# A change to a kernel

A Trainium2 kernel in Tile. Each change is traced through the code before it is run; then its result is given, and at the end why.

## The inputs

From the reference program:

~~~python
D_MODEL = 1024
BATCH = 1
SEQ = 256
DEPTH = 1
CHUNK = 64
Q_BLOCK = 128
EPS = 1e-6
FOX_HEADS = 4
FOX_DIM = 128
GDN_HEADS = 4
GDN_DK = 128
GDN_DV = 128
GDN_CONV = 4
SB_HEADS = 4
SB_DIM = 128
MEM_TOKENS = 256
MEM_HEADS = 4
MEM_DIM = 128
D_FF = 2816
FFN_CONV = 3
N_BRANCH = 3
FOX_W = FOX_HEADS * FOX_DIM
GDN_KW = GDN_HEADS * GDN_DK
GDN_VW = GDN_HEADS * GDN_DV
SB_W = SB_HEADS * SB_DIM
MEM_W = MEM_HEADS * MEM_DIM
IN_SPLITS = (
    FOX_W, FOX_W, FOX_W, FOX_HEADS,
    GDN_KW, GDN_KW, GDN_VW, GDN_HEADS, GDN_HEADS, GDN_VW,
    SB_W, SB_W, SB_W,
    N_BRANCH * D_MODEL,
)
N_IN = sum(IN_SPLITS)
RET_WIDTH = D_MODEL // 2
RET_HEADS = 4
RET_HEAD_DIM = RET_WIDTH // RET_HEADS
CONV_WIDTH = D_MODEL - RET_WIDTH
CONV_GROUPS = 8
CONV_K = 3
MIX_WIDTH = RET_WIDTH + CONV_WIDTH
IN_COLS = 4 * RET_WIDTH + 3 * CONV_WIDTH
CHUNK_2 = 128
ROPE_BASE = 10000.0
N_GROUPS = 8
EXPERTS_PER_GROUP = 8
N_EXPERTS = N_GROUPS * EXPERTS_PER_GROUP
TOP_K = 2
MOE_BLOCK = 128
def setup_inputs(seed=0):
    out = dict(first_inputs(seed))
    for name, value in second_inputs(seed + 1).items():
        if name != "x":
            out[name + "_2"] = value
    return out
def setup_inputs(seed=0):
    import zlib
    import numpy as np
    out = dict(_drawn_inputs(seed))
    spreads = {}
    factors = {'fox_qnorm': 5.192,
     'fox_knorm': 7.632,
     'gdn_onorm': 3.56,
     'gate_bias': 8.0,
     'norm_xq': 8.0,
     'norm_mem': 8.0,
     'mq_norm': 8.0,
     'mk_norm': 8.0,
     'ffn_conv_b': 4.565,
     'ret_gn_w_2': 5.577,
     'norm2_w_2': 3.207,
     'router_g_b_2': 8.0,
     'router_e_b_2': 8.0,
     'final_norm_w_2': 2.845}
    for name, (base, spread) in spreads.items():
        noise = np.random.default_rng([zlib.crc32(name.encode()), seed]).standard_normal(out[name].shape)
        drawn = base * np.exp(spread * noise) if base else spread * noise
        out[name] = __import__('jax').numpy.asarray(drawn.astype(out[name].dtype))
    for name, factor in factors.items():
        out[name] = (out[name] * factor).astype(out[name].dtype)
    return out
~~~

## The kernel

This version passes the check below. Parts that the changes do not touch are left out, as marked.

~~~python
import math
from contextlib import ExitStack
import numpy as np
import concourse.bass as bass
import concourse.tile as tile
from concourse import mybir
from concourse._compat import with_exitstack
F32 = mybir.dt.float32
F32R = mybir.dt.float32r
I32 = mybir.dt.int32
BF16 = mybir.dt.bfloat16
AF = mybir.ActivationFunctionType
# ... lines 13 to 16 left out
P = 128
T = 256
D = 1024
NE = 64
CAP = 32
# ... lines 22 to 39 left out
def _const_tables():
# ... lines 41 to 83 left out
    for c in (c1, c2, c3):
        off, cols, o = {}, [], 0
        for k, v in c.items():
            v = np.asarray(v, dtype=f)
            v = np.broadcast_to(v, (128, v.shape[1]))
            off[k] = (o, v.shape[1])
            cols.append(v)
            o += v.shape[1]
        out.append((off, np.ascontiguousarray(np.concatenate(cols, 1))))
    return out
(C1O, C1V), (C2O, C2V), (C3O, C3V) = _const_tables()
# ... lines 95 to 97 left out
class _Engine:
# ... lines 99 to 101 left out
    def __getattr__(self, op):
        f = getattr(self._r, op)
        def call(*a, **k):
            r = f(*a, **k)
            if "dma" not in op:
                out = k.get("out", a[0] if a else None)
                n = 1
                for d in out.shape[1:]:
# ... lines 110 to 124 left out
class _Sched:
    STALL = "stall"
    def __init__(self):
        self.clk = {"PE": 0.0, "ACT": 0.0, "DVE": 0.0, "POOL": 0.0}
        self.active, self.cur, self.emitted, self.end = [], None, 0, 0.0
        self.fin, self.fin_t = {}, {}
# ... lines 131 to 146 left out
    def step(self, g):
        prev, e0, end0 = self.cur, self.emitted, self.end
# ... lines 149 to 155 left out
        if self.emitted > e0:
            g.ready = max(g.ready, self.end + 0.15)
        done = self.emitted > e0 or not alive
        self.cur, self.end = prev, end0
        return done
    def pump(self):
        for g in self.active[:]:
            for _ in range(4):
# ... lines 164 to 182 left out
    def done(self, name):
        self.fin[name] = self.fin.get(name, 0) + 1
        self.fin_t[name] = max(self.fin_t.get(name, 0.0), self.cur.ready if self.cur else 0.0)
    def wait(self, name, n=1):
        while self.fin.get(name, 0) < n:
# ... lines 188 to 195 left out
        self.tiles, self.per = tiles, per
# ... lines 197 to 209 left out
def kernel_body(ctx: ExitStack, tc: tile.TileContext, I: dict, out: bass.AP):
    nc = tc.nc
    sc = _Sched()
    ACT, DVE, POOL = _Engine(sc, "ACT", nc.scalar), _Engine(sc, "DVE", nc.vector), _Engine(sc, "POOL", nc.gpsimd)
    PE, SP = nc.tensor, nc.sync
    spawn, run, drain, done, wait, banks, STALL = sc.spawn, sc.run, sc.drain, sc.done, sc.wait, sc.banks, sc.STALL
    keep = ctx.enter_context(tc.tile_pool(name="keep", bufs=1))
    psum = ctx.enter_context(tc.tile_pool(name="psum", bufs=1, space=bass.MemoryType.PSUM))
    ctx.enter_context(tc.manual_schedule())
    def bank(tag, counted=True):
        if counted:
            sc.live[tag] += 1
            assert sc.live[tag] <= sc.cap[tag], tag
        return psum.tile([P, 512], F32, name="pb" + tag, tag=tag, bufs=sc.cap[tag])
    def free(*tags):
        for t in tags:
            sc.live[t] -= 1
            assert sc.live[t] >= 0, t
    def dump(name, ap):
        if DBG is not None and name in DBG:
            SP.dma_start(DBG[name], ap)
    def mm(o, l, r, start, stop):
        PE.matmul(o, l, r, start=start, stop=stop, skip_group_check=True)
        n = 1
        for d in r.shape[1:]:
            n *= d
        if r.dtype == F32R:
            sc.charge("PE", 0.00042 * n + 0.008 if n >= 256 else 0.21)
        else:
            sc.charge("PE", max(0.1, 0.00167 * n + 0.01))
    def tr(o, i, idt):
        PE.transpose(o, i, idt)
        sc.charge("PE", 0.11)
# ... lines 243 to 246 left out
    one = keep.tile([P, 1], F32, name="one")
    DVE.memset(one, 1.0)
    dmy = keep.tile([P, 1], F32, name="dmy")
# ... lines 250 to 253 left out
    def copy(o, i, **k):
        ACT.activation(o, i, AF.Copy, **k)
# ... lines 256 to 259 left out
    def split(hi, lo, src):
        copy(hi, src)
        yield
        DVE.tensor_sub(lo, src, hi.bitcast(F32))
    cst3 = keep.tile([P, C3V.shape[1]], F32, name="cst3")
    nc.scalar.dma_start(cst3[:, 0:P], I["cst3"][:, 0:P])
    table(AF.Exp)
    xres = keep.tile([P, 2, D], F32, name="xres", tag="xres")
    def load_x(c):
        s = slice(c * 256, (c + 1) * 256)
        SP.dma_start(xres[:, :, s], I["x"][0, :, s].rearrange("(i p) d -> p i d", p=P))
    pv = keep.tile([P, NPV], F32, name="pv")
    nc.scalar.dma_start(pv, I["pv"])
    rb = keep.tile([P, NRB], F32, name="rb")
    wsm = keep.tile([P, 8, 12], F32, name="wsm")
    def c3(name):
        o, w = C3O[name]
        return cst3[:, o:o + w]
    ident, ones = c3("ident"), c3("ones")
    def pvc(name, j=0, n=1):
        o = PV[name] + j
        return pv[:, o:o + n]
# ... lines 282 to 287 stand in the diff
    def add_ring(pool, n, name, at=0):
        ring[at:at] = [(pool, "%s%d" % (name, r)) for r in range(n)]
    def ring_tile(shape, name="raw"):
        slot = ring.pop(0)
        ring.append(slot)
        return slot[0].tile(shape, F32, name=name, tag=slot[1], bufs=1)
    rawp = ctx.enter_context(tc.tile_pool(name="rawp", bufs=1))
    add_ring(rawp, NRA, "ra")
    specs = []
    def add_chunk(w, r0, nr, c0, ncol, mode):
        specs.append((w[r0:r0 + nr, c0:c0 + ncol].rearrange("(k p) n -> p k n", p=P), nr // P, ncol, mode))
    hi_q, lo_q, pieces = {}, {}, {}
    st = {"hi": 0, "lo": 0, "pos": 0, "raw": None}
    between = {}
    def emit_hi():
        n = st["hi"]
        ap, a, b, mode = specs[n // 2]
        if n % 2 == 0:
            st["raw"] = ring_tile([P, a, b])
# ... lines 307 to 313 left out
            for f in between.pop(n // 2, []):
# ... lines 315 to 321 left out
        copy(hi, src)
        hi_q[n] = (src, hi, sh)
        st["hi"] += 1
    def emit_lo():
# ... lines 326 to 329 left out
        pieces[n] = (hi, lo, sc.clk["DVE"] + 0.15)
        st["lo"] += 1
    def get_piece(held=0):
# ... lines 333 to 336 left out
        sc.clk["PE"] = max(sc.clk["PE"], t)
# ... lines 338 to 392 left out
    wsp = ctx.enter_context(ExitStack())
    xpool = ctx.enter_context(tc.tile_pool(name="xpool", bufs=1, side="right"))
    small = ctx.enter_context(tc.tile_pool(name="small", bufs=1, side="right"))
    wpool = wsp.enter_context(tc.tile_pool(name="wpool", bufs=1, side="right"))
    a1 = ExitStack()
    ap1 = a1.enter_context(tc.tile_pool(name="ap1", bufs=1, side="right"))
    cst1 = ap1.tile([P, C1V.shape[1]], F32, name="cst1")
    between[1] = [lambda: SP.dma_start(wsm, I["wsm"].rearrange("(k p) n -> p k n", p=P)),
                  lambda: SP.dma_start(cst3[:, P:], I["cst3"][:, P:]),
                  lambda: SP.dma_start(rb, I["rb"].to_broadcast([P, NRB]))]
    between[3] = [lambda: SP.dma_start(cst1, I["cst1"])]
# ... lines 404 to 406 left out
    def slot(tag, shape, name, dt):
        sc.live[tag] += 1
        assert sc.live[tag] <= sc.cap[tag], tag
        return ap1.tile(shape, dt, name=name, tag=tag, bufs=sc.cap[tag])
    def s4(shape, name, dt=F32):
        return slot("s4", shape, name, dt)
    def s2(shape, name, dt=F32):
        return slot("s2", shape, name, dt)
    def g2(name):
        return slot("g2", [P, 8, 64], name, F32)
    def new_x():
        return _X([xpool.tile([P, 8, T], F32R, name="xh", tag="xh"), xpool.tile([P, 8, T], F32R, name="xl", tag="xl")], 0)
# ... lines 419 to 422 left out
    def xt_steps(src, c, X, gname, ss):
        yield from banks(1)
        pb = bank("fg")
# ... lines 426 to 432 left out
        for d, k in enumerate(ks):
            if len(X.parts) == 1:
                DVE.tensor_scalar(X[0][:, k], pb[:, d * T:(d + 1) * T], pvc(gname, k), None, op0=ALU.mult)
            else:
                copy(X[0][:, k], pb[:, d * T:(d + 1) * T], scale=pvc(gname, k))
# ... lines 438 to 446 left out
    def rsqrt_ops(t, dst, src, scale):
        a, y, q = t[:, 0], t[:, 1], t[:, 2]
        DVE.tensor_scalar(a, src, scale, EPS, op0=ALU.mult, op1=ALU.add)
        E = POOL
        DVE.tensor_scalar(q.bitcast(I32), a.bitcast(I32), 1, None, op0=ALU.arith_shift_right)
        E.tensor_scalar(y.bitcast(I32), q.bitcast(I32), -1.0, float(0x5f3759df), op0=ALU.mult, op1=ALU.add)
        E.tensor_scalar(a, a, -0.5, None, op0=ALU.mult)
        for r in range(3):
# ... lines 455 to 457 left out
            E.tensor_mul(dst if r == 2 else y, q, y)
    def rsqrt_cols(t, dst, src, scale, cols):
        def each(f):
            for c in cols:
                f(*(v[:, c:c + 1] for v in (t[:, 0], t[:, 1], t[:, 2], dst, src)))
# ... lines 463 to 470 left out
    def rsqrt_steps(dst, src, scale, n):
        t = small.tile([P, 3, n], F32, name="rsq", tag="rsq%d" % n, bufs=4)
        rsqrt_ops(t, dst, src, scale)
        sc.lag(2.0)
        yield
    def rstd_steps(stt, name):
        ss, rstd, rstdB = stt
        s = small.tile([P, 2], F32, name="ssum", tag="ssum", bufs=2)
        DVE.tensor_reduce(s, ss, axis=AX.X, op=ALU.add)
        yield from rsqrt_steps(rstd, s, 1.0 / D, 2)
        yield
        if rstdB is not None:
            yield from banks(1)
            pb = bank("fg")
            for i in range(2):
                mm(pb[:, i * P:(i + 1) * P], rstd[:, i:i + 1].to_broadcast([P, P]), ident, True, True)
            yield
            copy(rstdB, pb[:, :T])
            free("fg")
            yield
        done(name)
# ... lines 492 to 496 left out
    def b2(rb_, n=2):
        return rb_[:, None, :].to_broadcast([P, n, T])
# ... lines 499 to 505 left out
    def tm_piece(pb, W, X, k0, K, first, last):
        while X.ready < k0 + K:
            yield STALL
        for i in range(2):
            for k in range(K):
                s = slice(i * P, (i + 1) * P)
# ... lines 512 to 520 left out
        pb = bank("mm")
# ... lines 522 to 528 left out
        yield from banks(2, "mm")
        pbs = [bank("mm"), bank("mm")]
        yield from need(X, 4)
        yield from tm_piece(pbs[0], get_piece(), X, 0, 4, True, False)
        yield
        W = get_piece()
        yield from tm_piece(pbs[1], get_piece(1), X, 0, 4, True, False)
        yield
        yield from need(X, 8)
        for c in range(2):
            yield from tm_piece(pbs[c], get_piece() if c else W, X, 4, 4, False, True)
            spawn(posts(c, pbs[c]))
            yield
    def chunk_tm(X, post):
        yield from banks(1, "mm")
        pb = bank("mm")
        for h in range(2):
            yield from tm_piece(pb, get_piece(), X, 4 * h, 4, h == 0, h == 1)
            if h == 1:
                spawn(post(pb))
# ... lines 549 to 554 stand in the diff
            emit_lo()
        elif c < 2:
            load_x(c)
        spawn(xt_steps(xres, c, X0, "norm_mix", None))
        drain()
    def rstd0_steps():
        for c in range(4):
            squares(xres, c, st0[0])
            yield
        yield from rstd_steps(st0, "rstd0")
    spawn(rstd0_steps())
    rstd, rstdB = st0[1], st0[2]
    t_ = {}
    def fmt(name, shape):
        if name not in t_:
            yield from banks(1, "s4")
            t_[name] = s4(shape, name)
    def norm_sums(srcs, pb):
        sqs = []
# ... lines 574 to 588 left out
    def norm_steps(items, inv, name):
        n = 8 * len(items)
        yield from banks(1)
        pb = bank("fg")
        yield from norm_sums([x for x, _, _ in items], pb)
# ... lines 594 to 597 left out
        for t, (x, gain, f) in enumerate(items):
            for p in range(2):
                yield from banks(1)
                pb = bank("fg")
                for q in range(4):
                    c = 8 * t + 4 * p + q
                    mm(pb[:, q * P:(q + 1) * P], r[:, c:c + 1].to_broadcast([P, P]), ident, True, True)
# ... lines 605 to 609 left out
        for _ in items:
            done(name)
    for n, w in (("gdn_conv", 48), ("gate_bias", 24)):
        DVE.tensor_scalar(pvc(n, 0, w), pvc(n, 0, w), 0.5, None, op0=ALU.mult)
# ... lines 614 to 616 left out
    def post_fm(name, c, pb):
        yield from wait("rstd0")
        if name != "gt":
            yield from fmt(name, [P, 4, T])
            dst = t_[name][:, 2 * c:2 * c + 2, :]
        src = r2(pb)
        if name in ("fq", "fk", "sk"):
            DVE.tensor_mul(dst, src, b2(rstdB))
            free("mm")
        elif name == "sq":
            DVE.scalar_tensor_tensor(dst, src, SC, b2(rstdB), op0=ALU.mult, op1=ALU.mult)
            free("mm")
        elif name == "gz":
            yield from banks(1, "s2")
            y = s2([P, 2, T], "zt")
            DVE.scalar_tensor_tensor(dst, src, 0.5, b2(rstdB), op0=ALU.mult, op1=ALU.mult)
            free("mm")
            yield
            act(y, dst, AF.Tanh)
            yield
            DVE.scalar_tensor_tensor(dst, y, 1.0, dst, op0=ALU.add, op1=ALU.mult)
            free("s2")
        elif name in ("gq", "gk", "gv"):
# ... lines 640 to 648 left out
            for d in range(2):
                copy(y[:, d], pad[:, d, 3:], scale=pvc("gdn_conv", 3 * 12 + ct + d))
# ... lines 651 to 658 left out
            act(dst, y, AF.Tanh)
            yield
            DVE.scalar_tensor_tensor(dst, dst, 1.0, y, op0=ALU.add, op1=ALU.mult)
# ... lines 662 to 672 left out
        done(name)
    def post_tm(name, c, pb):
        yield from wait("rstd0")
        yield from fmt(name, [P, 2, 512])
        dst = t_[name]
        for i in range(2):
            copy(dst[:, i, c * 256:(c + 1) * 256], pb[:, i * T:(i + 1) * T], scale=rstd[:, i:i + 1])
        free("mm")
        yield
        done(name)
    wsmr = []
    def smalls():
        yield from banks(1)
        pb = bank("fg")
# ... lines 687 to 707 left out
        def rbb(n):
            return rb[:, None, RB[n]:RB[n] + 4].to_broadcast([P, 2, 4])
# ... lines 710 to 720 left out
        DVE.tensor_scalar(bt, bt, 1.0, None, op0=ALU.add)
# ... lines 722 to 724 left out
        DVE.scalar_tensor_tensor(lf[:, :, 4:8], lf[:, :, 4:8], -1.0, ea[:, None, :].to_broadcast([P, 2, 4]),
# ... lines 726 to 728 left out
        done("smalls")
    def blocks(o, l, r, q0, q1):
        for q in range(q0, q1):
            for a in range(2):
                s = slice(a * 64, a * 64 + 64)
                mm(o[s, q * 64:(q + 1) * 64], l[s, q], r[s, q] if len(r.shape) == 3 else r[s], True, True)
    def gdn():
# ... lines 736 to 742 left out
        DVE.tensor_mul(rG, c1("triL")[:, None, :].to_broadcast([P, 8, 64]), g8[:, :, None].to_broadcast([P, 8, 64]))
# ... lines 744 to 758 left out
        DVE.tensor_sub(nd, r2(pg, 8), gcs[:, 0:8, None].to_broadcast([P, 8, 64]))
        free("fg", "fg")
        dT, dC = g2("dT"), nd
        DVE.tensor_add(dT, nd, c1("dmT")[:, None, :].to_broadcast([P, 8, 64]))
        DVE.tensor_sub(dC, c1("dm")[:, None, :].to_broadcast([P, 8, 64]), nd)
# ... lines 764 to 773 left out
        DVE.tensor_mul(dC, dC, be8[:, :, None].to_broadcast([P, 8, 64]))
# ... lines 775 to 781 left out
        for r, p in ((ck, pk), (cq, pq)):
            for i in range(2):
                for h in range(4):
                    for a in range(2):
                        s = slice(i * P + a * 64, i * P + a * 64 + 64)
                        c = slice((i * 4 + h) * 64, (i * 4 + h + 1) * 64)
# ... lines 788 to 793 left out
        eyeb = c1("eye")[:, None, :].to_broadcast([P, 8, 64])
        L1 = g2("Lm")
        DVE.tensor_mul(L1, L, c1("M1")[:, None, :].to_broadcast([P, 8, 64]))
# ... lines 797 to 800 left out
        done("aT")
        def lm(b):
            m = g2("Lm")
            POOL.tensor_mul(m, L, c1("M%d" % b)[:, None, :].to_broadcast([P, 8, 64]))
# ... lines 805 to 808 left out
        pb = bank("fg")
# ... lines 810 to 812 left out
        copy(rs(U), pb)
        free("fg")
        yield
        for b in (2, 4, 8, 16, 32):
# ... lines 817 to 825 left out
            copy(V[:, 4:8], r2(pb, 8)[:, 4:8])
# ... lines 827 to 853 left out
        for i in range(2):
            for h in range(4):
                for a in range(2):
                    s = slice(a * 64, a * 64 + 64)
# ... lines 858 to 860 left out
        for a in range(2):
            copy(wT[:, a].rearrange("p a b -> p (a b)"), pw[a])
        free("fg", "fg")
        yield
        for i in range(2):
            yield from banks(1)
            pb = bank("fg")
            for h in range(4):
                for a in range(2):
                    s = slice(a * 64, a * 64 + 64)
                    mm(pb[s, h * P:(h + 1) * P], U[s, i * 4 + h], vb[s, i, h * P:(h + 1) * P], True, True)
            yield
            copy(u[:, i], pb)
# ... lines 874 to 878 left out
        for n in range(4):
            i, a = divmod(n, 2)
            s = slice(a * 64, a * 64 + 64)
# ... lines 882 to 911 left out
            if n < 3:
                Sn = g2("St").rearrange("p a b -> p (a b)").rearrange("p (a b) -> p a b", a=4)
                if n:
                    DVE.tensor_mul(Sn, Sp, et[:, 16 + n * 4:20 + n * 4, None].to_broadcast([P, 4, P]))
# ... lines 916 to 924 left out
    def gdn_qg():
# ... lines 926 to 932 left out
        for i in range(2):
            yield from banks(2, "s2")
            rQ = s2([P, 4, P], "rQ")
            DVE.tensor_mul(rQ, c1("triB")[:, None, :].to_broadcast([P, 4, P]),
                           glog[:, i, 4:8, None].to_broadcast([P, 4, P]))
# ... lines 938 to 951 left out
        for i in range(2):
            for what in "kv":
# ... lines 954 to 959 left out
                for d, w in ((kbg, "be"), (ktl, "et")) if what == "k" else ((vb, "beta"),):
                    DVE.tensor_mul(r2(d[:, i], 4), r2(pb, 4), sm[w][:, i * 4:i * 4 + 4, None].to_broadcast([P, 4, P]))
                free("fg")
                yield
                done("tm")
# ... lines 965 to 969 left out
    def gdn_out(i, po):
# ... lines 971 to 977 left out
        on = sq
        DVE.tensor_mul(on, r2(po, 4), r[:, 1, :, None].to_broadcast([P, 4, P]))
# ... lines 980 to 982 left out
        pb = bank("fg")
# ... lines 984 to 994 left out
        if sc.fin.get("yb", 0) == 1:
            free("s4")
        yield
        done("yb")
    def softmax_tail(Sb, hs, nk, vt, y, qs, scale=None, vwait=None):
# ... lines 1000 to 1002 left out
        for pb, hh in Sb:
            n = len(hh)
            DVE.tensor_reduce(mx[:, hh[0]:hh[0] + n], r2(pb[:, :n * N], n), axis=AX.X, op=ALU.max, negate=True)
# ... lines 1006 to 1011 left out
        for pb, hh in Sb:
            yield from banks(1, "s2")
            pt = s2([P, len(hh), N], "pexp")
            for q, h in enumerate(hh):
# ... lines 1016 to 1018 left out
            Pb.append((pt, hh))
            yield
        DVE.reciprocal(sm[:, hs[0]:hs[0] + len(hs)], sm[:, hs[0]:hs[0] + len(hs)])
        for pt, hh in Pb:
            DVE.tensor_mul(pt, pt, sm[:, hh[0]:hh[0] + len(hh), None].to_broadcast([P, len(hh), N]))
# ... lines 1024 to 1027 left out
        per = 512 // (n * P)
        for k0 in range(0, nk, per):
# ... lines 1030 to 1032 left out
            for kt in range(k0, k0 + m):
                for pt, hh in Pb:
                    for q, h in enumerate(hh):
# ... lines 1036 to 1038 left out
            if k0 + m == nk:
                free(*["s2" for _ in Pb])
            yield from banks(1, "s2")
            t = s2([P, m * n, P], "pT")
            if k0 == 0:
                copy(rs(t), pb[:, :m * n * P])
# ... lines 1045 to 1068 left out
    def fox(i):
        lf, fq, fk = t_["logf"], t_["fq"], t_["fk"]
        N = (i + 1) * P
        per = 512 // N
# ... lines 1073 to 1075 left out
        for pb, hh in Sb:
            for q, h in enumerate(hh):
# ... lines 1078 to 1080 left out
                mm(o, lf[:, 0, h:h + 1].to_broadcast([P, P]), cst1[:, oT:oT + N], False, False)
                if i == 1:
                    mm(o[:, P:], lf[:, 1, h:h + 1].to_broadcast([P, P]), c1("ntri"), False, False)
                mm(o[:, i * P:], identr, mfoxr, False, True)
                yield
        yield from softmax_tail(Sb, [0, 1, 2, 3], i + 1, lambda: t_["fv"], "ya", slice(i * P, (i + 1) * P),
                                vwait=("fv", 2))
        yield
        done("ya")
# ... lines 1090 to 1094 left out
    def stick():
# ... lines 1096 to 1153 left out
        done("yc")
# ... lines 1155 to 1159 left out
    def bg_a1():
        for n, (name, c, mode) in enumerate(order):
# ... lines 1162 to 1164 left out
            if n == 5:
                copy(identr, c1("ident"))
                copy(mfoxr, c1("mfox"))
                copy(msbr, c1("msb"))
            if n == 2:
                for x in range(2):
                    wsmr.append(small.tile([P, 8, 12], F32R, name="wsm%d" % x))
                copy(wsmr[0], wsm)
# ... lines 1173 to 1190 left out
    def post_mix(b, n, ct, pb):
# ... lines 1192 to 1199 left out
        DVE.scalar_tensor_tensor(t, g, 1.0, r2(pb), op0=ALU.add, op1=ALU.mult)
# ... lines 1201 to 1209 left out
        for d in range(2):
            k = ct + d
            copy(mixT[0][:, k], m[:, d], scale=0.5)
# ... lines 1213 to 1255 left out
    def mem_prep():
# ... lines 1257 to 1262 left out
        g = sc.cur
        g.ready = sc.clk["PE"] + 8.0
# ... lines 1265 to 1278 left out
    while mixT.ready < 8:
        sc.force()
# ... lines 1281 to 1290 left out
    def post_mk(c, pb):
# ... lines 1292 to 1295 left out
        done("mk")
    def post_mq(c, pb):
# ... lines 1298 to 1301 left out
        done("mq%d" % c)
        done("mq")
    def post_mv(c, pb):
        for i in range(2):
            copy(mv[:, i, c * 256:(c + 1) * 256], pb[:, i * T:(i + 1) * T], scale=stm[1][:, i:i + 1])
        free("mm")
        yield
        done("mv%d" % c)
    rq = {}
    def mq_norm(c):
# ... lines 1312 to 1314 left out
        sq, pb = s4([P, 2, T], "nsq"), bank("fg")
# ... lines 1316 to 1325 left out
        done("rq%d" % c)
# ... lines 1327 to 1338 left out
    def cross_tail(c, i, pb):
        hs = [2 * c, 2 * c + 1]
        yield from softmax_tail([(pb, hs)], hs, 2, lambda: mv, ym, slice(i * P, (i + 1) * P),
                                scale=(lambda h: rq[c][:, 2 * (h % 2) + i:2 * (h % 2) + i + 1], wait("rq%d" % c)), vwait=("mv%d" % c, 1))
        yield
        done("ym%d" % c)
        if sc.fin.get("ym0", 0) == 2:
            ym.ready = 4 if sc.fin.get("ym1", 0) == 2 else 2
# ... lines 1347 to 1379 left out
        pb = bank("mm")
# ... lines 1381 to 1385 left out
    pools = {}
    def to_ffn():
        dump("x2", xres)
        a1.close()
        rawB = ctx.enter_context(tc.tile_pool(name="rawB", bufs=1))
        add_ring(rawB, NRB2, "rb", 2)
        pools["a2"] = ExitStack()
        pools["ap2"] = pools["a2"].enter_context(tc.tile_pool(name="ap2", bufs=1, side="right"))
    gx = {}
    def post_up(f, pbs):
        yield from wait("rstd2")
        ap2 = pools["ap2"]
        ys = []
# ... lines 1399 to 1406 left out
        for w in range(2):
# ... lines 1408 to 1412 left out
            ys.append(y)
# ... lines 1414 to 1419 left out
        act(ys[0], ys[0], AF.Silu)
        yield
        DVE.tensor_mul(ys[0], ys[0], ys[1])
# ... lines 1423 to 1425 left out
        yield from split(gh, gl, ys[0])
        gx[f] = (gh, gl)
        yield
        done("g%d" % f)
    accs = []
    def down_part(f, kk, hf, W):
        gh, gl = gx[f]
        c = slice(hf * 512, hf * 512 + 512)
        for i in range(2):
            s = slice(i * P, (i + 1) * P)
            mm3(accs[2 * i + hf], (gh[:, kk, s], gl[:, kk, s]), (W[0][:, 0, c], W[1][:, 0, c]), f == 0 and kk == 0,
                f == NF - 1 and kk == 1)
    def ffn_end(hf):
        c = slice(hf * 512, hf * 512 + 512)
        for i in range(2):
            DVE.tensor_add(xres[:, i, c], xres[:, i, c], accs[2 * i + hf])
            free("fg")
        for q in range(2):
            spawn(xt_steps(xres, 2 * hf + q, X3[0], "norm1_w_2", st3[0]))
    X3 = [None]
    st3 = new_stats("n1")
    def bg_ffn():
        to_ffn()
        for f in range(NF + 2):
# ... lines 1450 to 1472 left out
            if f > 1:
                yield from wait("g%d" % (f - 2))
                if f == 2:
                    yield from banks(4)
                    accs.extend(bank("fg") for _ in range(4))
                if f == NF:
                    X3[0] = new_x()
                if f < NF + 1:
                    for kk in range(2):
                        W = get_piece()
                        for hf in range(2):
                            down_part(f - 2, kk, hf, W)
                            yield
                else:
                    W = [get_piece(), get_piece(1)]
                    for hf in range(2):
                        for kk in range(2):
                            down_part(f - 2, kk, hf, W[kk])
                            yield
                        ffn_end(hf)
                        yield
    run(bg_ffn())
    X3 = X3[0]
    spawn(rstd_when(X3, st3, "rstd3"))
    rstd3, rstdB3 = st3[1], st3[2]
    def to_m2():
        dump("x3", xres)
        pools["a2"].close()
        px = wsp.enter_context(tc.tile_pool(name="px", bufs=1, side="right"))
        for x, nm in enumerate(("xrch", "xrcl")):
# ... lines 1503 to 1516 stand in the diff
    def c2(name):
        o, w = C2O[name]
        return pools["cst2"][:, o:o + w]
    def w2(shape, name):
        return pools["ap3"].tile(shape, F32, name=name, tag="r2", bufs=6)
    def tables():
        yield from wait("rstd3")
        DVE.tensor_mul(rt["cr"], c2("cos"), rstdB3)
        DVE.tensor_mul(rt["sr"], c2("sin"), rstdB3)
        DVE.tensor_mul(rt["r2B"], rstdB3, rstdB3)
        yield
        done("tables")
    cv = {}
    xrc = _X([None, None], 0)
    def post_m2(name, c, pb):
        src = r2(pb)
        yield from wait("tables")
        if name in ("q", "k"):
            s = SC if name == "q" else 1.0
            dst = rt[name][:, 2 * c:2 * c + 2]
            t = w2([P, 2, T], "rot")
            for o in (0, 64):
                i = 64 - o
                DVE.scalar_tensor_tensor(t[o:o + 64], src[i:i + 64], s,
                                         rt["sr"][i:i + 64, None, :].to_broadcast([64, 2, T]), op0=ALU.mult, op1=ALU.mult)
            DVE.scalar_tensor_tensor(dst, src, s, b2(rt["cr"]), op0=ALU.mult, op1=ALU.mult)
            free("mm")
            DVE.tensor_add(dst, dst, t)
        elif name in ("v", "g"):
            for i in range(2):
                act(rt[name][:, i, c * 256:(c + 1) * 256], src[:, i], AF.Silu if name == "g" else AF.Copy,
                    scale=rstd3[:, i:i + 1])
            free("mm")
        elif name == "gc":
            cv["gc"] = w2([P, 2, T], "gcr")
            DVE.tensor_mul(cv["gc"], src, b2(rt["r2B"]))
            free("mm")
        elif name == "u":
            pad = pools["ap3"].tile([P, 2, T + 2], F32, name="mpad", tag="mpad", bufs=1)
# ... lines 1556 to 1561 left out
            for d in range(2):
                copy(y[:, d], pad[:, d, 2:], scale=pvc("conv_w_2", 8 + 2 * c + d))
# ... lines 1564 to 1569 left out
            done("cy%d" % c)
# ... lines 1571 to 1581 left out
        done("m_" + name)
    def retention():
# ... lines 1584 to 1586 left out
        q, k, v = rt["q"], rt["k"], rt["v"]
# ... lines 1588 to 1595 left out
        for h in range(4):
            copy(kdt[:, h], pk[:, h * P:(h + 1) * P], scale=c2("kd")[:, h:h + 1])
# ... lines 1598 to 1615 left out
        copy(rs(stt), pk)
        free("fg")
        yield
        for n in range(2):
            yield from banks(1)
            po = bank("fg")
            for h in range(4):
                c = slice(h * P, (h + 1) * P)
                mm(po[:, c], sT[n][:, c], v[:, n, c], True, n == 0)
                if n:
                    mm(po[:, c], qd[:, h], stt[:, h], False, True)
            spawn(ret_out(n, po))
            yield
    def ret_out(n, po):
        o3 = r2(po, 4)
        m = small.tile([P, 3, 4], F32, name="gnm", tag="gnm", bufs=2)
        DVE.tensor_reduce(m[:, 0], o3, axis=AX.X, op=ALU.add)
        DVE.tensor_scalar(m[:, 0], m[:, 0], 1.0 / 128, None, op0=ALU.mult)
        oc = w2([P, 4, P], "oc")
        DVE.tensor_sub(oc, o3, m[:, 0, :, None].to_broadcast([P, 4, P]))
        free("fg")
        yield
        sq = w2([P, 4, P], "osq2")
        ACT.activation(rs(sq), rs(oc), AF.Square)
        yield
        DVE.tensor_reduce(m[:, 1], sq, axis=AX.X, op=ALU.add)
        yield from rsqrt_steps(m[:, 2], m[:, 1], 1.0 / 128, 4)
# ... lines 1643 to 1648 stand in the diff
        for h in range(4):
            tr(pb[:, h * P:(h + 1) * P], oc[:, h], ident)
        yield
        y = sq
        DVE.tensor_mul(y, r2(pb, 4), pv[:, PV["ret_gn_w_2"]:PV["ret_gn_w_2"] + 4, None].to_broadcast([P, 4, P]))
        free("fg")
        yield
        yield from split(xrc[0][:, 0:4, n * P:(n + 1) * P], xrc[1][:, 0:4, n * P:(n + 1) * P], y)
        yield
        done("ret")
        if sc.fin["ret"] == 2:
            xrc.mark(0)
            xrc.mark(2)
    def bg_m2():
        to_m2()
        for n, (name, c) in enumerate(M2):
            yield from banks(1, "mm")
            pb = bank("mm")
            for h in range(2):
# ... lines 1668 to 1673 left out
                if h == 1:
                    spawn(post_m2(name, c, pb))
                yield
    run(bg_m2())
    x4 = {}
    class X4T:
        def __getitem__(self, idx):
            k = idx[1]
            if k not in x4:
                x4[k] = small.tile([P, T], F32, name="x4T", tag="rstdB", bufs=2)
            return x4[k]
    X4 = _X([X4T()], 0)
    st4 = new_stats("n2", False)
    while xrc.ready < 8:
        sc.force()
    pools["a3"].close()
    mp = ctx.enter_context(tc.tile_pool(name="mp", bufs=1))
    wrt = mp.tile([P, 8, 72], F32, name="wrt")
    nc.gpsimd.dma_start(wrt, I["wrt"].rearrange("(k p) n -> p k n", p=P))
# ... lines 1693 to 1701 stand in the diff
        DVE.tensor_add(xres[:, :, s], xres[:, :, s], r2(pb))
        free("mm")
        yield
        if c:
            yield from wait("lg", 4 * c)
        yield from xt_steps(xres, c, X4, "norm2_w_2", st4[0])
        yield
        if not plg:
            yield from banks(1)
            plg.append(bank("fg"))
        for k in (2 * c, 2 * c + 1):
            for i in range(2):
                mm(plg[0][:, i * 72:(i + 1) * 72], x4[k][:, i * P:(i + 1) * P], wrt[:, k], sc.fin.get("lg", 0) == 0, False)
                done("lg")
    def bg_o2():
        for c in range(4):
            yield from chunk_tm(xrc, lambda pb: post_o2(c, pb))
    run(bg_o2())
    drain()
    dump("x4", xres)
    wg, wu, wd = I["w_gate_2"][0], I["w_up_2"][0], I["w_down_2"][0]
    chunks = {}
    nload = [0]
    seq = []
    for e in range(NE + 1):
        seq += [(e, r) for r in range(4) if e < NE] + [(e - 1, r) for r in (4, 5) if e > 0]
    def load_chunks(upto):
        while nload[0] < min(upto, 6 * NE):
            e, r = seq[nload[0]]
            if r < 4:
                src = (wg, wu)[r % 2][e].rearrange("(p k) n -> p k n", p=P)[:, (r // 2) * 4:(r // 2) * 4 + 4, :]
                t = ring_tile([P, 4, 512])
            else:
                src = wd[e, (r - 4) * 256:(r - 3) * 256, :].rearrange("(k p) n -> p k n", p=P)
                t = ring_tile([P, 2, D])
            SP.dma_start(t, src)
# ... lines 1738 to 1746 stand in the diff
    DVE.tensor_reduce(s_, st4[0], axis=AX.X, op=ALU.add)
    rsqrt_cols(mp.tile([P, 3, 2], F32, name="rsdt"), rsd, s_, 1.0 / D, (0, 1))
    table(AF.Exp)
    pb = plg[0]
    def mt(shape, name):
        return mp.tile(shape, F32, name="r_" + name)
    lg = mt([P, 2, 72], "lg")
    for i in range(2):
        DVE.scalar_tensor_tensor(lg[:, i], pb[:, i * 72:(i + 1) * 72], rsd[:, i:i + 1],
                                 rb[:, RB["router_g_b_2"]:RB["router_g_b_2"] + 72], op0=ALU.mult, op1=ALU.add)
    free("fg")
    s8 = [P, 2, 8]
    def bc8(t):
        return t[:, :, None].to_broadcast(s8)
    prio = c3("prio")
    def first_max(dst, v, name):
        m, q, pm = mt([P, 2], name + "m"), mt(s8, name + "q"), mt([P, 2], name + "p")
        DVE.tensor_reduce(m, v, axis=AX.X, op=ALU.max)
        for i in range(2):
            DVE.scalar_tensor_tensor(q[:, i], v[:, i], m[:, i:i + 1], prio, op0=ALU.is_equal, op1=ALU.mult)
        DVE.tensor_reduce(pm, q, axis=AX.X, op=ALU.max)
        DVE.tensor_tensor(dst, q, bc8(pm), op=ALU.is_equal)
# ... lines 1769 to 1772 left out
    DVE.tensor_mul(em, lg[:, :, 8:72].rearrange("p i (g e) -> p i g e", g=8),
                   gsel[:, :, :, None].to_broadcast([P, 2, 8, 8]))
# ... lines 1775 to 1782 left out
    DVE.tensor_mul(M, gsel[:, :, :, None].to_broadcast([P, 2, 8, 8]), m8[:, :, None, :].to_broadcast([P, 2, 8, 8]))
# ... lines 1784 to 1796 left out
    R1 = mt([P, 2, 64], "R1")
    DVE.scalar_tensor_tensor(R1, pr[:, 0:128].rearrange("p (i e) -> p i e", i=2), 1.0, M64, op0=ALU.add, op1=ALU.mult)
    def gates():
        DVE.tensor_reduce(gz, gp, axis=AX.X, op=ALU.add)
        DVE.tensor_reduce(ez, ep, axis=AX.X, op=ALU.add)
        DVE.reciprocal(gz, gz)
        DVE.reciprocal(ez, ez)
        DVE.tensor_mul(ep, ep, bc8(ez))
        g8, den = mt(s8, "g8"), mt([P, 2], "den")
        DVE.tensor_mul(g8, ep, m8)
        DVE.tensor_reduce(den, g8, axis=AX.X, op=ALU.add)
        DVE.reciprocal(den, den)
        DVE.tensor_mul(den, den, gz)
        DVE.tensor_mul(g8, g8, bc8(den))
        DVE.tensor_mul(G.rearrange("p i (g e) -> p i g e", g=8), gsel[:, :, :, None].to_broadcast([P, 2, 8, 8]),
                       g8[:, :, None, :].to_broadcast([P, 2, 8, 8]))
        DVE.scalar_tensor_tensor(Gov, R1, CAP + 0.5, G, op0=ALU.is_gt, op1=ALU.mult)
        DVE.tensor_reduce(cm, pr[:, 128:192], axis=AX.X, op=ALU.max)
        DVE.tensor_scalar(nov, cm, CAP + 0.5, float(NE), op0=ALU.is_gt, op1=ALU.mult)
    G, Gov, cm = mt([P, 2, 64], "G"), mt([P, 2, 64], "Gov"), mt([P, 1], "cm")
    nov = mp.tile([P, 1], I32, name="nov")
    mb = ctx.enter_context(tc.tile_pool(name="mb", bufs=1, side="right"))
    NR = len(ring)
    io = c3("io")
# ... lines 1821 to 1832 stand in the diff
            pb = bank("mm", False)
            for k in range(4):
                for i in range(2):
                    mm(pb[:, k * P:(k + 1) * P], xk[:, i, :, kh * 4 + k], oh[:, i].rearrange("p e s -> p (e s)"),
                       i == 0, i == 1)
# ... lines 1838 to 1847 stand in the diff
        S = small.tile([P, T], F32, name="Se", tag="sqj", bufs=2)
        ACT.copy(S, pb[:, :T])
        return S
    def overflow():
        n = nc.values_load(nov[0:1, 0:1], min_val=0, max_val=NE,
                           skip_runtime_bounds_check_because="it is 0 or the number of experts")
        tT, ab, wt_ = ring_tile([P, 8, T]), ring_tile([P, 2, 8, P]), ring_tile([P, 2, D])
        a, b, w = ab[:, 0], ab[:, 1], wt_[:, 0]
        dg = small.tile([P, 2, P], F32, name="dg", tag="rstdB", bufs=2)
        for i in range(2):
            DVE.tensor_scalar(dg[:, i], ident, rsd[:, i:i + 1], None, op0=ALU.mult)
        with tc.For_i(0, n) as ei:
            gc = small.tile([P, 2, 1], F32, name="ov_g", tag="ssum", bufs=2)
            DVE.tensor_copy(gc, Gov[:, :, bass.ds(ei, 1)])
            for k in range(8):
                pb = bank("mm", False)
                for i in range(2):
                    mm(pb[:, i * P:(i + 1) * P], xk[:, i, :, k], dg[:, i], True, True)
                DVE.tensor_scalar(tT[:, k], pb[:, 0:T], pvc("norm2p", k), None, op0=ALU.mult)
            for f in range(4):
                c = slice(f * P, (f + 1) * P)
                SP.dma_start(a, wg[bass.ds(ei, 1)].rearrange("o (p k) n -> p (o k) n", p=P)[:, :, c])
                SP.dma_start(b, wu[bass.ds(ei, 1)].rearrange("o (p k) n -> p (o k) n", p=P)[:, :, c])
                SP.dma_start(w, wd[bass.ds(ei, 1), c, :].rearrange("o p n -> p (o n)"))
                pb = bank("mm", False)
                for x, wt in enumerate((a, b)):
                    for k in range(8):
                        mm(pb[:, x * T:(x + 1) * T], wt[:, k], tT[:, k], k == 0, k == 7)
                hh = mb.tile([P, T], F32, name="ov_h", tag="hh", bufs=2)
                ACT.activation(hh, pb[:, 0:T], AF.Silu)
                DVE.tensor_mul(hh, hh, pb[:, T:])
                for i in range(2):
                    for hf in range(2):
                        po = bank("mm", False)
                        mm(po, hh[:, i * P:(i + 1) * P], w[:, hf * 512:(hf + 1) * 512], True, True)
                        t = wt_[:, 1, hf * 512:(hf + 1) * 512]
                        DVE.tensor_scalar(t, po, gc[:, i], None, op0=ALU.mult)
                        DVE.tensor_add(Y[2 * i + hf], Y[2 * i + hf], t)
    def gate_up(e):
        xt = xg[e // 4]
        ck_ = [chunks.pop((e, r)) for r in range(4)]
        gu = bank("mm", False)
        es = slice((e % 4) * CAP, (e % 4 + 1) * CAP)
        for k in range(8):
            for q in range(4):
                w = ck_[(k // 4) * 2 + q // 2]
                mm(gu[q * 32:(q + 1) * 32, 0:256], xt[:, k, es], w[:, k % 4, (q % 2) * 256:(q % 2) * 256 + 256],
                   k == 0, k == 7)
        h = mb.tile([P, 256], F32, name="hh", tag="hh", bufs=2)
        act(h[64:], gu[0:64, 0:256], AF.Silu)
        DVE.tensor_mul(h[64:], h[64:], gu[64:, 0:256])
        return h
    def turn(h):
        pt = bank("fg", False)
        for c in range(2):
            tr(pt[:, c * 64:(c + 1) * 64], h[64:, c * P:(c + 1) * P], ident[64:, 64:])
# ... lines 1904 to 1936 stand in the diff
        if 0 < e < NE - 1:
            down(e - 1, gT)
# ... lines 1939 to 1945 stand in the diff
                    mm(Y[2 * i + hf], ident, xres[:, i, hf * 512:(hf + 1) * 512], True, False)
        if e == NE - 2:
# ... lines 1948 to 1964 stand in the diff
    DVE.tensor_reduce(fr[:, 0], fs, axis=AX.X, op=ALU.add)
    rsqrt_cols(ft, fr[:, 1], fr[:, 0], 1.0 / D, (0, 1))
    for i in range(2):
        for hf in range(2):
            s = slice(hf * 512, (hf + 1) * 512)
            if hf:
                DVE.tensor_scalar(xout[:, i, s], xout[:, i, s], fr[:, 1, i:i + 1], None, op0=ALU.mult)
            else:
                copy(xout[:, i, s], xout[:, i, s], scale=fr[:, 1, i:i + 1])
            SP.dma_start(out[0, i * P:(i + 1) * P, s], xout[:, i, s])
def prepare(inputs):
    a = {k: np.ascontiguousarray(np.asarray(v)) for k, v in inputs.items()}
    pvv = np.concatenate([a[n].reshape(-1, 128) for n, _ in PV_ITEMS], 0).T
    arrays = {"pv": np.concatenate([pvv, a["norm2_w_2"].reshape(128, 8)], 1),
              "rb": np.concatenate([a[n].reshape(1, -1) for n, _ in RB_ITEMS], 1),
              "wsm": np.ascontiguousarray(np.concatenate([a["w_in"][0][:, O_FF:O_FF + 4], a["w_in"][0][:, O_GB:O_GB + 4],
                                                          a["w_in"][0][:, O_GA:O_GA + 4]], 1)),
              "wrt": np.ascontiguousarray(np.concatenate([a["router_g_w_2"][0],
                                                          a["router_e_w_2"][0].transpose(1, 0, 2).reshape(D, 64)], 1)),
              "cst1": C1V, "cst2": C2V, "cst3": C3V}
# ... lines 1985 to 1989 left out
def kernel(**inputs):
# ... lines 1991 to 1995 left out
    aps = {n: nc.dram_tensor(f"in_{n}_dram", v.shape, mybir.dt.from_np(v.dtype), kind="ExternalInput").ap()
# ... lines 1997 to 2002 left out
~~~

## The check

Each version is built for the chip and then run in the instruction-level simulator with its race detector on. The run must end, and the outputs must be finite and agree with the reference within bounds. A version can fail by a data race, a semaphore race, a deadlock, NaN or inf, wrong values, a read of memory that it has not written, or a refusal by the build. The simulator fills memory that was never written with NaN and refuses most reads of bytes that still belong to an earlier tile. Tile gives a tile its slot at its first write; tiles of one tag take their slots in the order in which the code first writes them, while other ready work may be reordered; a deadlock over slots is found when the kernel is built.

## Change 1, to the kernel above

~~~diff
--- before.py
+++ after.py
@@ -282,6 +282,12 @@
     eps = keep.tile([P, 1], F32, name="eps")
     DVE.memset(eps, EPS)
     SC = float(np.float32(128 ** -0.5))
+    wk = keep.tile([P, P], BF16, name="wk")
+    DVE.memset(wk, 1.0)
+    def warm(n):
+        pb = bank("mm", False)
+        for _ in range(n):
+            nc.tensor.matmul(pb, wk, wk[:, None, :].to_broadcast([P, 4, P]), start=True, stop=True, skip_group_check=True)
     LOOK = 3
     NRA, NRB2, NRC, NRD = 4, 6, 4, 5
     ring = []
@@ -549,6 +555,7 @@
             yield
     X0 = new_x()
     st0 = new_stats("mix")
+    warm(10)
     for c in range(4):
         if c == 2:
             emit_hi()
@@ -1503,14 +1510,16 @@
             xrc.parts[x] = px.tile([P, 8, T], F32R, name=nm)
         pools["a3"] = ExitStack()
         ap3 = pools["ap3"] = pools["a3"].enter_context(tc.tile_pool(name="ap3", bufs=1, side="right"))
-        pools["cst2"] = ap3.tile([P, C2V.shape[1]], F32, name="cst2")
+        pools["a3r"] = ExitStack()
+        ap3r = pools["a3r"].enter_context(tc.tile_pool(name="ap3r", bufs=1, side="right"))
+        pools["cst2"] = ap3r.tile([P, C2V.shape[1]], F32, name="cst2")
         nc.gpsimd.dma_start(pools["cst2"], I["cst2"])
-        qk = ap3.tile([P, 8, T], F32, name="rqk", tag="qk")
+        qk = ap3r.tile([P, 8, T], F32, name="rqk", tag="qk")
         rt["q"], rt["k"] = qk[:, 0:4], qk[:, 4:8]
         for n in ("v", "g"):
-            rt[n] = ap3.tile([P, 2, 512], F32, name="r" + n, tag="r" + n)
+            rt[n] = ap3r.tile([P, 2, 512], F32, name="r" + n, tag="r" + n)
         for n in ("r2B", "cr", "sr"):
-            rt[n] = ap3.tile([P, T], F32, name=n)
+            rt[n] = (ap3 if n == "r2B" else ap3r).tile([P, T], F32, name=n)
         spawn(tables())
         spawn(retention())
     rt = {}
@@ -1643,6 +1652,10 @@
         yield from wait("m_g", 2)
         DVE.tensor_mul(oc, oc, m[:, 2, :, None].to_broadcast([P, 4, P]))
         DVE.tensor_mul(rs(oc), rs(oc), rt["g"][:, n])
+        done("rg")
+        if sc.fin["rg"] == 2:
+            pools["a3r"].close()
+            add_ring(ctx.enter_context(tc.tile_pool(name="rawC", bufs=1)), 3, "rc", 8)
         yield
         yield from banks(1)
         pb = bank("fg")
@@ -1693,9 +1706,8 @@
     stri, onesb = mp.tile([P, P], BF16, name="strib"), mp.tile([P, P], BF16, name="onesb")
     POOL.tensor_copy(stri, c3("stri"))
     POOL.tensor_copy(onesb, ones)
-    rawC = ctx.enter_context(tc.tile_pool(name="rawC", bufs=1))
-    add_ring(rawC, NRC, "rc", 8)
-    ring[12:12] = [(xpool, "xh"), (xpool, "xl")]
+    add_ring(ctx.enter_context(tc.tile_pool(name="rawD", bufs=1)), 1, "rd", 13)
+    ring[13 + 1:13 + 1] = [(xpool, "xh"), (xpool, "xl")]
     plg = []
     def post_o2(c, pb):
         s = slice(c * 256, (c + 1) * 256)
@@ -1738,9 +1750,10 @@
             chunks[e, r] = t
             nload[0] += 1
     load_chunks(len(ring))
+    warm(31)
     wsp.close()
-    rawD = ctx.enter_context(tc.tile_pool(name="rawD", bufs=1))
-    add_ring(rawD, NRD, "rd")
+    rawE = ctx.enter_context(tc.tile_pool(name="rawE", bufs=1))
+    add_ring(rawE, 5, "re")
     load_chunks(len(ring))
     rsd = mp.tile([P, 2], F32, name="rsd")
     s_ = mp.tile([P, 2], F32, name="s4s")
@@ -1821,12 +1834,14 @@
     Y = [bank("fg", False) for q in range(4)]
     xg = {}
     xk = xres.rearrange("q i (p k) -> q i p k", k=8)
-    def onehot(dst, q4):
+    def each4(v, e0, n):
+        return v[:, :, e0:e0 + n, None].to_broadcast([P, 2, 4, CAP])
+    def onehot(dst, e0, n=4):
         DVE.tensor_tensor(dst, io.rearrange("p (e s) -> p e s", e=4)[:, None].to_broadcast([P, 2, 4, CAP]),
-                          R1[:, :, q4 * 4:q4 * 4 + 4, None].to_broadcast([P, 2, 4, CAP]), op=ALU.is_equal)
+                          each4(R1, e0, n), op=ALU.is_equal)
     def gather(q4):
         oh = mb.tile([P, 2, 4, CAP], F32, name="oh", tag="oh", bufs=1)
-        onehot(oh, q4)
+        onehot(oh, 4 * q4)
         DVE.tensor_mul(oh, oh, rsd[:, :, None, None].to_broadcast([P, 2, 4, CAP]))
         xt = xg[q4] = mb.tile([P, 8, P], F32, name="xt", tag="xt", bufs=1)
         for kh in range(2):
@@ -1838,10 +1853,10 @@
             DVE.tensor_mul(xt[:, kh * 4:kh * 4 + 4], r2(pb, 4),
                            pvc("norm2p", kh * 4, 4)[:, :, None].to_broadcast([P, 4, P]))
             yield
-    def weights_of(q4):
+    def weights_of(e0, n=4):
         S4 = small.tile([P, 2, 4, CAP], F32, name="S4", tag="rstdB", bufs=2)
-        onehot(S4, q4)
-        DVE.tensor_mul(S4, S4, G[:, :, q4 * 4:q4 * 4 + 4, None].to_broadcast([P, 2, 4, CAP]))
+        onehot(S4, e0, n)
+        DVE.tensor_mul(S4, S4, each4(G, e0, n))
         pb = bank("mm", False)
         for i in range(2):
             tr(pb[:, i * P:(i + 1) * P], S4[:, i].rearrange("p e s -> p (e s)"), ident)
@@ -1904,33 +1919,38 @@
         gT = mb.tile([P, 2, 64], F32, name="gT", tag="gT", bufs=2)
         DVE.tensor_copy(rs(gT), pt[:, 0:P])
         return gT
-    def down(e, gT, between=None):
-        dn = bank("fg" if between else "mm", False)
+    def down(e, gT):
+        dn = bank("mm", False)
         for hf in range(2):
-            if hf and between:
-                between()
             w = chunks.pop((e, 4 + hf))
             for c in range(2):
                 for q in range(4):
                     mm(dn[q * 32:(q + 1) * 32, 0:256], gT[:, c, hf * 32:(hf + 1) * 32],
                        w[:, c, q * 256:(q + 1) * 256], hf == 0 and c == 0, hf == 1 and c == 1)
+            if hf == 0 and e == NE - 1:
+                warm(6)
+        if e == NE - 1:
+            y = mb.tile([P, 256], F32, name="yl", tag="hh", bufs=2)
+            ACT.copy(y[:, 0:P], dn[:, 0:P])
+            DVE.tensor_copy(y[:, P:], dn[:, P:256])
+            return y
         if e % 4 == 0:
             ys[e // 4] = mb.tile([P, D], F32, name="ye", tag="ye", bufs=1)
         y = ys[e // 4][(e % 4) * CAP:(e % 4 + 1) * CAP]
         for q in range(4):
             (DVE.tensor_copy if q % 2 else ACT.copy)(y[:, q * 256:(q + 1) * 256], dn[q * 32:(q + 1) * 32, 0:256])
-    def combine_one(q4, S, i, hf):
-        mm(Y[2 * i + hf], S[:, i * P:(i + 1) * P], ys[q4][:, hf * 512:(hf + 1) * 512], False, q4 == NE // 4 - 1)
-    def combine(q4, S):
+    def combine(q4, S, n=P):
         for i in range(2):
             for hf in range(2):
-                combine_one(q4, S, i, hf)
+                mm(Y[2 * i + hf], S[0:n, i * P:(i + 1) * P], ys[q4][0:n, hf * 512:(hf + 1) * 512], False, False)
     for _ in gather(0):
         pass
     gates()
     ys, gT = {}, None
     for e in range(NE):
         load_chunks(4 * e + 2 * max(0, e - 1) + NR)
+        if e == NE - 1:
+            overflow()
         h = gate_up(e)
         nxt = gather(e // 4 + 1) if e % 4 == 3 and e < NE - 1 else iter(())
         next(nxt, None)
@@ -1939,7 +1959,7 @@
         next(nxt, None)
         gT, g0 = turn(h), gT
         if e % 4 == 1:
-            S = weights_of(e // 4)
+            S = weights_of(e - 1)
         if e == 3:
             for i in range(2):
                 for hf in range(2):
@@ -1948,17 +1968,21 @@
             fin = ring_tile([P, 2, D])
             nc.gpsimd.dma_start(fin[:, 0], I["fnw"].to_broadcast([P, D]))
         if e == NE - 1:
+            Sl = weights_of(e, 1)
             xout = ring_tile([P, 2, D])
             down(e - 1, g0)
-            down(e, gT, overflow)
+            combine(e // 4, Sq, 3 * CAP)
+            yl = down(e, gT)
         if e % 4 == 0 and e > 0:
             combine(e // 4 - 1, Sq)
-        if e % 4 == 3:
+        if e % 4 == 2:
             Sq = S
     fs, fr, ft = mt([P, 2, 2], "fs"), mt([P, 2, 2], "fr"), mt([P, 3, 2], "ft")
     for i in range(2):
+        for q in range(4):
+            c = slice(q * 32, (q + 1) * 32)
+            mm(Y[2 * i + q // 2][:, (q % 2) * 256:(q % 2) * 256 + 256], Sl[c, i * P:(i + 1) * P], yl[c], False, True)
         for hf in range(2):
-            combine_one(NE // 4 - 1, Sq, i, hf)
             s = slice(hf * 512, (hf + 1) * 512)
             ACT.activation(fin[:, 1, s], Y[2 * i + hf], AF.Square, accum_out=fs[:, i, hf:hf + 1])
             DVE.tensor_mul(xout[:, i, s], Y[2 * i + hf], fin[:, 0, s])
~~~

### Trace

1. The hunks in order.
 - Hunk 1 adds `wk`, a BF16 [P, P] tile in `keep`, and `warm(n)`, which takes one uncounted `mm` bank.
 - Hunk 2 adds `warm(10)`.
 - Hunk 3 splits the M2 pool: `cst2`, `rqk`, `rv`, `rg`, `cr`, `sr` go to a new right-side `ap3r`; `r2B` stays in `ap3`.
 - Hunk 4 closes `a3r` after the second use of `rt["g"]` and opens `rawC` (3 ring slots, at 8).
 - Hunk 5 adds `rawD` (1 slot, at 13) and places `xh`, `xl` after it.
 - Hunk 6 adds `warm(31)` and renames the five-slot pool `rawE`.
 - Hunks 7 and 8 make `onehot` and `weights_of` take a first expert and a count.
 - Hunk 9 puts `dn` always in `mm`, gives expert 63 its own result `yl` (tag `hh`), drops `combine_one`, and moves `overflow()` ahead of `gate_up(63)`.
 - Hunks 10 and 11 add `Sl`, combine group 15 over 96 rows, move `Sq = S` to e % 4 == 2, and finish Y with four K = 32 matmuls per i.

2. `warm`: `DVE.memset(wk, 1.0)` is the writer before the first read. The moving operand is [P, 4, P] with a zero step, 512 columns, into one 2 KiB bank. Both operands are BF16 in SBUF. Nobody reads `pb`, so its slot frees once the matmuls end. The warming matmuls use `start=True` in a bank of their own, so no other group's bits are cleared.

3. Does anything read `ap3r` after it closes? `c2("cos")` and `c2("sin")` are read in `tables`, before any post. `cr` and `sr` are read by the q and k posts, which `retention` needs. `rt["v"]` for n = 1 is read in `retention` before `spawn(ret_out(1, po))`. `rt["g"]` is read just before `done("rg")`, and closing needs `sc.fin["rg"] == 2`. `r2B`, still wanted by `gc`, stays in `ap3`. The printed lines leave no late reader; lines 1571 to 1581 are left out.

4. Pool order and space: on the right, `ap3r` is opened after `ap3` and closed before it. On the left, `rawC`, the `mp` pool, `rawD` and `rawE` follow in stack order. Three slots of 8 KiB need 24 KiB, while `ap3r` frees 8 + 4 + 4 + 1 + 1 = 18 KiB plus `cst2`, whose width is left out. The total cannot be formed.

5. Ring: 10 slots, plus 3 at 8 makes 13; `rd` at 13 makes 14; `xh`, `xl` make 16; five `re` at the head make 21, so `NR` = 21. The seq has 384 loads, and pop j shares a slot with pop j − 21.
 - At e = 61, 244 + 120 + 21 = 385, so all loads are out.
 - `fin` is pop 384, on the slot of load 363, the second half of down 59, consumed at e = 60.
 - Overflow's three tiles are pops 385 to 387, on loads 364 to 366 (gate and up of expert 61).
 - `xout` is pop 388, on load 367, also expert 61.
 All those readers are issued before e = 63, so moving `overflow()` leaves no slot cycle.

6. Is Y in a fit state for the earlier overflow? `combine(14)` runs at e = 60. The loop adds into Y through DVE. Later matmuls use start False onto bits that TensorE set, so they accumulate. The Trainium skill, PSUM page, says VectorE writes neither set nor clear the bits. The values survive.

7. `Sq`: S is made at e = 1, 5, …, 61 and handed over at 2, 6, …, 62. At e = 4, `combine(0, Sq)` gets group 0. At e = 63, `combine(15, Sq, 96)` reads rows of experts 60, 61, 62; `down(62)` has just written rows 64 to 95 of `ys[15]`. Row block 96 to 127 is neither written nor read. Tag `sqj` has two slots, for `Sq` and `Sl`.

8. `weights_of(63, 1)`: `v[:, :, 63:64, None]` is [P, 2, 1, 1], broadcast to [P, 2, 4, CAP]. Given that `io` repeats the same slot numbers for each of its four parts, as the n = 4 use needs, the transpose holds expert 63's weights four times, at partitions 0, 32, 64, 96. `yl` has rows q·32 + s and 256 columns, both halves written by the two copies. The arithmetic of `Sl[c]` against `yl[c]` is therefore right: quarter q of the output goes to columns q·256 onward.

9. `mm` banks at e = 63 come in the order gu(63), the transpose of `Sl`, dn(62), dn(63), warm. Each bank before dn(63) is emptied by ACT or DVE instructions that need no later PE work. `hh` goes h(63), then `yl`, two slots. No deadlock there.

10. Now the closing matmuls, traced for i = 0:
 - q = 0: `Sl[0:32, 0:128]` and `yl[0:32]` into `Y[0][:, 0:256]`.
 - q = 1: `Sl[32:64, 0:128]` and `yl[32:64]` into `Y[0][:, 256:512]`.
 - q = 2: partitions 64 to 95 into `Y[1][:, 0:256]`.
 - q = 3: partitions 96 to 127 into `Y[1][:, 256:512]`.
 The contraction is 32 rows starting at 0, 32, 64, 96, so these are four row tiles of the array. Each output has 128 partitions and touches all four quadrants. Does anything hold q = 1 until q = 0 has finished writing bank `Y[0]`?

11. Both are TensorE instructions, with no other engine's instruction between them. Issue order is all they have, and the columns are disjoint, so there is no data dependence either. The Trainium skill's TensorE page says small-K matmuls in distinct row groups run concurrently, starting about 4 ns apart, while 256 columns stream far longer. Its PSUM page says different row tiles may not access one bank at the same time, that software must order them, and that two such writes into one bank × quadrant raise the collision at four or more fp32 columns. Here there are 256. Queue order does not cure this across row tiles, and nothing in the added loop waits.

12. Does the passing code contain the same form? In `blocks`, K = 64 tiles at 0 and 64 write `o[s, ...]`, different quadrants of a bank, which do not collide. The U·vb loop writes `pb[s, ...]`, likewise. For `wT` the results leave by `copy(wT[:, a]..., pw[a])`, one bank per partition half a; its matmul line is left out. `gate_up` and `down` contract over all 128 rows with different column tiles. The printed old lines never put two row tiles into the same bank and quadrant; the new tail does so for pairs (0, 1) and (2, 3), for both i.

13. Weighing: the ring, the moved overflow, `Sq` and the expert 63 layout hold. The `rawC` space total cannot be closed. The fault that the printed lines support is the pair of adjacent K = 32 matmuls from different row tiles into one Y bank, met on every run because the four are issued back to back. The forecast is a PSUM bank conflict in the last accumulation, reported as a race. The doubt left is whether the simulator models concurrent row tiles for fp32 matmuls.

Verdict before the run: it fails with a data race (chance of passing: 30 in 100).

### Result

The version failed with a data race.

~~~text
PsumBankConflict: PSUM bank conflict (core 0): PE WRITE(pbfg_8333) and the earlier PE WRITE(pbfg_8333) both use PSUM bank 3, partitions 0-31, and nothing orders them: the earlier instruction is PE instruction #9026 and engine PE is only synchronized with PE instructions through #9025. PSUM collision: two Tensor Engine matmuls from different row tiles (stationary operands at SBUF partitions 0 and 32, tiling mode 32x128) write the same PSUM bank quadrant (partitions 0-127 and 0-127) without ordering. The PE array runs different row tiles of one tiling mode concurrently; on trn2 this is NRT error 1004 (PSUM_COLLISION) at 4 or more fp32 columns per matmul and silently wrong sums at 1-2 columns.
Prior Instruction I-13878 :  PE Matmult wait:S[DVE_49]>=1171 out=[dt.float32@pbfg_8333_set:[[512, 128], [1, 256]]] in=[dt.float32@yl_13872_set:[[256, 32], [1, 256]], dt.float32@Se_13820_set:[[256, 32], [1, 128]]] start_tensor_calc=False stop_tensor_calc=True tile_size=(32, 128) tile_position=(0, 0) 
Current Instruction I-13879 :  PE Matmult out=[dt.float32@pbfg_8333_set+256:[[512, 128], [1, 256]]] in=[dt.float32@yl_13872_set+8192:[[256, 32], [1, 256]], dt.float32@Se_13820_set+8192:[[256, 32], [1, 128]]] start_tensor_calc=False stop_tensor_calc=True tile_size=(32, 128) tile_position=(32, 0)  update:S[PE_49]+=2
~~~

## Trying a fix

Steps 10 and 11 already found this fault. I-13878 is q = 0 at row tile (0, 0); I-13879 is q = 1 at (32, 0). Both write bank 3 through `pbfg_8333`, the second at column 256. PE #9026 is not ordered before I-13879, because queue order reaches only #9025. Full-height contractions through zero-masked weights remove the row tiles.

~~~diff
--- before.py
+++ after.py
@@ -1971,4 +1971,9 @@
             Sl = weights_of(e, 1)
             xout = ring_tile([P, 2, D])
+            Sm = ring_tile([P, 4, T])
+            DVE.memset(Sm, 0.0)
+            for q in range(4):
+                c = slice(q * 32, (q + 1) * 32)
+                DVE.tensor_copy(Sm[c, q], Sl[c])
             down(e - 1, g0)
             combine(e // 4, Sq, 3 * CAP)
@@ -1981,6 +1986,5 @@
     for i in range(2):
         for q in range(4):
-            c = slice(q * 32, (q + 1) * 32)
-            mm(Y[2 * i + q // 2][:, (q % 2) * 256:(q % 2) * 256 + 256], Sl[c, i * P:(i + 1) * P], yl[c], False, True)
+            mm(Y[2 * i + q // 2][:, (q % 2) * 256:(q % 2) * 256 + 256], Sm[:, q, i * P:(i + 1) * P], yl, False, True)
         for hf in range(2):
             s = slice(hf * 512, (hf + 1) * 512)
~~~

Each closing matmul now contracts all 128 rows, so no two use different row tiles. Zeros in `Sm[:, q]` cancel the other quarters of `yl`, whose 128 rows are all written and finite. `Sm` takes 4 KiB of an existing 8 KiB ring slot: pop 389, on load 368, the first half of down 60, read at e = 61. No space is added. The risk left is a second fault hidden in the last accumulation or its bounds. Chance of passing: 88 in 100.

The patched version passed the check.

The pass confirms the cure for the simulator and the build; the patched version was not run on a chip. All four closing matmuls per i now contract 128 rows, and the patch puts no wait between them. It gives up the K = 32 form and adds a memset, four DVE copies and one ring pop. "queue order reaches only #9025" is inexact: the queue does issue #9026 first, but that does not order its writes against another row tile's.

## Why change 1 failed

The deciding rule is in the Trainium skill's PSUM page and in the message: two TensorE writes from different row tiles of one tiling mode into one bank × quadrant need an order of their own, and disjoint columns do not help. The old `combine_one` contracted all 128 rows of `S` and `ys`, so its writes were never in different row tiles. A chip is harmed too: at 256 columns both sources give error 1004.

On a chip. The chip itself was not run.

The trace in hindsight. The forecast was right, and steps 10 and 11 decided it.

Recounted: 384 loads, 21 ring slots, 18 KiB plus `cst2`, and pops 384 to 388 on loads 363 to 367 all hold.

Step 9 leaves out that `overflow()` also draws on `mm` banks and on tag `hh`; its listed order stands without it. Steps 3, 4 and 12 lean partly on left-out lines, as they say.

The result settles the doubt whether the simulator models concurrent row tiles for fp32 matmuls, and the `rawC` space total did not stop the build. The pass of the patched version, which keeps the ring, the moved overflow and the `Sq` hand-over, agrees with steps 5 to 7.

To carry over. When a change splits a contraction into row tiles, such as K = 32 or K = 64 slices at different start partitions, list the PSUM bank and quadrants of each output: matmuls from different row tiles of one tiling mode need different banks or quadrants, or a real wait or an explicit drain, since disjoint columns and PE queue order do not suffice.
